# A change to a kernel

A Trainium2 kernel in raw Bass. Each change is traced through the code before it is run; then its result is given, and at the end why.

## The inputs

From the reference program:

~~~python
D_MODEL = 1024
BATCH = 1
SEQ = 256
DEPTH = 2
CHUNK = 64
N_MIXERS = 4
Q_BLOCK = 128
EPS = 1e-6
GMLP_CHUNK = 128
GMLP_WIDTH = 1024
GMLP_GROUPS = 8
GMLP_GROUP_DIM = GMLP_WIDTH // GMLP_GROUPS
DIFF_HEADS = 8
DIFF_HEAD_DIM = 64
DIFF_V_DIM = 2 * DIFF_HEAD_DIM
FOX_HEADS = 16
FOX_HEAD_DIM = 64
RNN_WIDTH = 1280
RNN_BLOCKS = 16
RNN_BLOCK_DIM = RNN_WIDTH // RNN_BLOCKS
RNN_CONV = 4
RGLRU_C = 8.0
D_FF = 2816
FFN_CONV = 3
REL_BUCKETS = 32
REL_MAX_DIST = 128
N_A = (DEPTH - 0 + N_MIXERS - 1) // N_MIXERS
N_B = (DEPTH - 1 + N_MIXERS - 1) // N_MIXERS
N_C = (DEPTH - 2 + N_MIXERS - 1) // N_MIXERS
N_D = (DEPTH - 3 + N_MIXERS - 1) // N_MIXERS
DEPTH_2 = 1
D_MIX = D_MODEL
MLA_HEADS = 8
MLA_NOPE = 64
MLA_ROPE = 32
MLA_V = 64
MLA_Q_RANK = 384
MLA_KV_RANK = 256
ROPE_BASE = 10000.0
MOBA_HEADS = 8
MOBA_HEAD_DIM = 64
MOBA_BLOCK = 256
MOBA_TOPK = 3
FFN_RES = 0.5
NEG_INF = -1e30
D_IN = sum(IN_SPLITS)
D_CAT = MLA_HEADS * MLA_V + MOBA_HEADS * MOBA_HEAD_DIM
def setup_inputs(seed=0):
    out = dict(first_inputs(seed))
    for name, value in second_inputs(seed + 1).items():
        if name != "x":
            out[name + "_2"] = value
    return out
def setup_inputs(seed=0):
    import zlib
    import numpy as np
    out = dict(_drawn_inputs(seed))
    spreads = {}
    factors = {'ffn_conv_b': 4.255,
     'ffn1_norm_2': 8.0,
     'mix_norm_2': 8.0,
     'mla_q_norm_2': 8.0,
     'mla_kv_norm_2': 8.0,
     'ffn2_norm_2': 23.134,
     'final_norm_2': 7.412}
    for name, (base, spread) in spreads.items():
        noise = np.random.default_rng([zlib.crc32(name.encode()), seed]).standard_normal(out[name].shape)
        drawn = base * np.exp(spread * noise) if base else spread * noise
        out[name] = __import__('jax').numpy.asarray(drawn.astype(out[name].dtype))
    for name, factor in factors.items():
        out[name] = (out[name] * factor).astype(out[name].dtype)
    return out
~~~

## The kernel

This version passes the check below. Parts that the changes do not touch are left out, as marked.

~~~python
import math
from contextlib import ExitStack
import concourse.bass as bass
from concourse import mybir
F32 = mybir.dt.float32
F32R = mybir.dt.float32r
I32 = mybir.dt.int32
ALU = mybir.AluOpType
ACT = mybir.ActivationFunctionType
AX_X = mybir.AxisListType.X
P = 128
T = 256
TT = T // P
D = 1024
KT = D // P
FF = 2816
NF = FF // P
W = 1024
RAWS = 5
RING = 8
EPS = 1e-6
NEG = -1.0e30
HEADS = 8
DIFF_D = 64
QD, RD = 96, 32
ROT = 64
Q_RANK, KV_RANK = 384, 256
SC = P + T
LAMBDA_INIT = 0.8 - 0.6 * math.exp(-0.3 * 1)
REL = 384
WARM = 6
GMLP = 0
FFN0 = GMLP + 3 * KT
DIFF = FFN0 + 3 * NF
FFN1 = DIFF + 4 * KT
FFN2 = FFN1 + 3 * NF
MIX = FFN2 + 3 * NF
FFN3 = MIX + 32
PANELS = FFN3 + 3 * NF
STARTS = [GMLP, FFN0, DIFF, FFN1, FFN2, MIX, FFN3, PANELS]
POST = (1, 2, 3, 4)
RESIDUAL = {5: 0.5, 6: 1.0, 7: 0.5}
C_LNG = 0
C_LNB = C_LNG + KT
C_QN = C_LNB + KT
C_KVN = C_QN + Q_RANK // P
C_SUB = C_KVN + KV_RANK // P
C_CONV = C_SUB + 1
N_PAR = C_CONV + 2 * NF * 8
K_ID, K_PERM, K_MASK, K_INV = 0, P, 2 * P, 2 * P + SC
N_CST = K_INV + 1
G_PRE, G_POST = 0, 8
def _ffn_order():
    seq = [("x", q) for q in range(4)]
    for f in range(2, NF):
        seq += [("g", f), ("u", f)]
        if 4 <= f < NF - 1:
            seq.append(("d", f - 4))
    return seq + [("d", f) for f in range(NF - 5, NF)]
FFN_ORDER = _ffn_order()
FFN_AT = {name: i for i, name in enumerate(FFN_ORDER)}
def build_program(nc, io):
    with ExitStack() as ctx:
        def sb(name, shape, dt=F32):
            return ctx.enter_context(nc.sbuf_tensor(name, shape, dt))
        def ps(name, shape):
            return ctx.enter_context(nc.psum_tensor(name, shape, F32))
        def sem(name):
            return ctx.enter_context(nc.semaphore(name))
        raw = sb("raw", [P, RAWS, W])
        WH = sb("w_high", [P, RING, W], F32R)
        WL = sb("w_low", [P, RING, W], F32R)
        h = sb("h", [P, TT, D])
        X2 = sb("x_parts", [P, KT, 2, T], F32R)
        AH = sb("a_high", [P, KT, T], F32R)
        AL = sb("a_low", [P, KT, T], F32R)
        c4h = sb("c4_high", [P, T], F32R)
        c4l = sb("c4_low", [P, T], F32R)
        gP = sb("gain_post", [P, D])
        gN = sb("gain_pre", [P, D])
        big1 = sb("big1", [P, 2048])
        big2 = sb("big2", [P, 2048])
        big3 = sb("big3", [P, HEADS * SC])
        w3 = sb("w3", [P, 3, 2 * 2 * SC])
        qk = sb("qk", [P, 2, 2, T])
        otk = sb("otk", [P, 2, TT, P])
        dist = sb("dist", [P, SC])
        cosk, sink, facq = (sb(n, [P, T]) for n in ("cosk", "sink", "facq"))
        krt, rot = sb("krt", [P, T]), sb("rot", [P, T])
        CRs, rkvs = sb("cr", [P, T]), sb("rkv", [P, T])
        par = sb("par", [P, N_PAR])
        cst = sb("cst", [P, N_CST])
        ones = sb("ones", [P, P])
        diag = sb("diag", [P, 4, P])
        rtc = sb("rtc", [P, 4])
        stdc = sb("stdc", [P, 4])
        eps = sb("eps", [P, 1])
        junk = sb("junk", [P, 40])
        ss1, ss2 = sb("ss1", [P, TT, 2]), sb("ss2", [P, TT, 2])
        bt1, sd1, rs1 = (sb(n, [P, TT]) for n in ("bt1", "sd1", "rs1"))
        bt, sd2, rs2 = (sb(n, [P, TT]) for n in ("bt", "sd2", "rs2"))
        g0 = sb("g0", [P, KT])
        lnst = sb("lnst", [P, TT, 2, 6])
        lnmv = sb("lnmv", [P, TT, 2])
        lnsd = sb("lnsd", [P, TT])
        lnr = sb("lnr", [P, TT])
        nm, sm, rs = (sb(n, [P, 2, 4]) for n in ("nm", "sm", "rs"))
        lamc = sb("lamc", [P, 2])
        ss = sb("ss", [P, TT, HEADS])
        ssd = sb("ssd", [P, TT, HEADS])
        ssr = sb("ssr", [P, TT, HEADS])
        lams = sb("lams", [P, 4])
        subg = sb("subg", [P, 1])
        lamrow = sb("lamrow", [P, 4, DIFF_D])
        posi = sb("posi", [P, T + TT], I32)
        posb = sb("posb", [P, 2, T + TT], I32)
        Y = ps("Y", [P, 4, 512])
        G = ps("G", [P, 4, 512])
        Z, PB = G[:, 2, :], G[:, 3, :]
        ident = cst[:, K_ID:K_ID + P]
        wa, wb, wc = (w3[:, i, :].rearrange("p (a b c) -> p a b c", a=2, b=2) for i in range(3))
        xn = w3[:, 1:3, :].rearrange("p a b -> p (a b)")[:, 0:TT * D].rearrange("p (t d) -> p t d", t=TT)
        posf = w3[:, 0, 0:3 * (T + TT)].rearrange("p (a b) -> p a b", a=3)
        vg = big1[:].rearrange("p (t c) -> p t c", t=TT)
        sg = big1[:].rearrange("p (k t) -> p k t", k=KT)
        u8 = big2[:].rearrange("p (k t) -> p k t", k=KT)
        xT = big2[:].rearrange("p (k t) -> p k t", k=KT)
        sqj = big2[:].rearrange("p (t d) -> p t d", t=TT)
        first2 = big1[:, 0:2 * 512].rearrange("p (t c) -> p t c", t=TT)
        wsT = big3[:, 0:D]
        off = big3[:, D:2 * D].rearrange("p (g t) -> p g t", g=KT)
        bsrow = big3[:, 2 * D:3 * D]
        bias = big3[:].rearrange("p (e c) -> p e c", e=HEADS)
        otok = big2[:].rearrange("p (t e d) -> p t e d", t=TT, e=HEADS)
        mobaV = big1[:, 0:1024].rearrange("p (t c) -> p t c", t=TT)
        mlaV = big1[:, 1024:2048].rearrange("p (t c) -> p t c", t=TT)
        qT = big2[:].rearrange("p (e t) -> p e t", e=HEADS)
        kT = big3[:, 0:2048].rearrange("p (e t) -> p e t", e=HEADS)
        craw = w3[:, 0, 0:5 * T].rearrange("p (k t) -> p k t", k=5)
        csq = w3[:, 1, 0:5 * T].rearrange("p (k t) -> p k t", k=5)
        CR, rkv = CRs[:], rkvs[:]
        relw = otk[:].rearrange("p a b c -> p (a b c)")[0:32, 0:HEADS + REL]
        lamp = otk[:, 1, :, 0:DIFF_D]
        relt = qk[:].rearrange("p a b c -> p (a b c)")[0:HEADS, 0:REL]
        CH = [AH[:, k, :] for k in range(4)] + [c4h[:]]
        CL = [AL[:, k, :] for k in range(4)] + [c4l[:]]
        def tok(t):
            return slice(t * P, (t + 1) * P)
        def half(c):
            return slice(c * 512, (c + 1) * 512)
        def x_half(part, t, c):
            return X2[:, 4 * c:4 * c + 4, part, tok(t)]
        def y_half(t, c):
            return Y[:, 2 * t + c, :].rearrange("p (j q) -> p j q", j=4)
        ld = [sem(f"landed{s}") for s in range(RAWS)]
        hi = sem("high_split")
        lo = sem("low_split")
        used = sem("panels_used")
        x_in = [sem(f"x_in{t}") for t in range(TT)]
        xt_in = [sem(f"xT_in{q}") for q in range(4)]
        g0_in, gn_in, gp_in = sem("gain_first_in"), sem("gain_pre_in"), sem("gain_post_in")
        par_in, cst_in, ws_in, rel_in, pos_in, lam_in, out_sem = (
            sem(n) for n in ("par_in", "cst_in", "ws_in", "rel_in", "pos_in", "lam_in", "out_stored"))
        consts = sem("consts_set")
        x0h, x0l, rs0_r, d0_r, r0_ps, r0_r = (
            sem(n) for n in ("x0_high", "x0_low", "rs0_r", "diag0_r", "spread0", "spread0_r"))
        fx_ps, fx_r, fx_T = sem("first_two_ps"), sem("first_two_r"), sem("first_two_turned")
        ws_masked, rowsum_r, off_r = sem("ws_masked"), sem("rowsum_r"), sem("off_r")
        relt_ps, relt_r, rel_wr, rel_rd, bias_r = (
            sem(n) for n in ("relt_ps", "relt_r", "rel_written", "rel_read", "bias_r"))
        pos_r, ang_r, sin_r, tab_r, dist_r = (sem(n) for n in ("pos_r", "ang_r", "sin_r", "tables_r", "dist_r"))
        lam_s, lam_e = sem("lam_sums"), sem("lam_exp")
        y_done, y_sq, yg_r, yb_r, y_std, h_r = (
            sem(n) for n in ("y_done", "y_squares", "y_gained", "yb_r", "y_std", "h_r"))
        h_sq0, h_sq1, bt_r, h_std, xn_r, xt_r, xh_r, xl_r, out_r = (
            sem(n) for n in ("h_squares0", "h_squares1", "bt_r", "h_std", "xn_r", "x_turned", "xh_r", "xl_r", "out_r"))
        tap2, taps, ac_r, pr, hh, hl = (
            sem(n) for n in ("tap2", "taps_r", "gated", "product", "hid_high", "hid_low"))
        v_ps, vg_r, mv_s, lnsd_r, vhat_r, u_sc, u_r, m_r, vp_r, s_r = (
            sem(n) for n in ("v_first", "vg_r", "mean_var", "lnsd_r", "vhat_r", "u_scaled", "u_r", "mixed_r", "vp_r", "s_r"))
        ah, al = sem("a_high_r"), sem("a_low_r")
        v_r, qk_r, sc_r, nm_r, ex_r, at_r, T_r, pt_r, pv_r, ov_r, ss_r, ot_r = (
            sem(n) for n in ("v_r", "qk_r", "scores_r", "negmax_r", "exp_r", "attn_r", "turned", "turned_r",
                             "pv_r", "ov_r", "ss_r", "out_turned"))
        ssd_r, on_r = sem("ssd_r"), sem("on_r")
        cu_r, csq_r, cms, cstd, cdiag, cbc, ch_r, cl_r, kr_ps, kr_r = (
# ... lines 187 to 190 left out
        scratch = nc.dram_tensor("rel_rows", [HEADS, 16 * REL], F32)
        scratch_ap = scratch.ap()
        block = ctx.enter_context(nc.Block())
        def linker(eng, s):
            n = [0]
            def link(ins):
                n[0] += 1
                ins.then_inc(s, 1)
                eng.wait_ge(s, n[0])
            return link
        Q_DONE = [(qu_ps, 1), (qu_ps, 2), (qu_ps, 3), (used, MIX + 21)]
        K_DONE = [(ku_ps, 1), (used, MIX + 22), (ku_ps, 2), (used, MIX + 23)]
        def seen_turns(a, m):
            return a if a < HEADS else HEADS + 2 * (a - HEADS) + m
        def quarter(b, t, c):
            return 4 * (b - 1) + 2 * t + c + 1
        def eighth(b, t):
            return 2 * (b - 1) + t + 1
# ... lines 209 to 211 left out
            def load(n):
                if n >= RAWS:
                    sp.wait_ge(lo, n - RAWS + 1)
                sp.dma_start(raw[:, n % RAWS, :], panels[n]).then_inc(ld[n % RAWS], 16)
            def gains(b):
                if b > 1:
                    sp.wait_ge(xn_r, 4 * (b - 1))
                sp.dma_start(gN[:], io["gains"][G_PRE + b:G_PRE + b + 1, :].to_broadcast([P, D])).then_inc(gn_in, 16)
                if b in POST:
                    if b > 1:
                        sp.wait_ge(h_r, 4 * (b - 1))
                    sp.dma_start(gP[:], io["gains"][G_POST + b - 1:G_POST + b, :].to_broadcast([P, D]))\
                        .then_inc(gp_in, 16)
            def x_part(q):
                sp.dma_start(xT[:, 2 * q:2 * q + 2, :], io["xT"][:, 2 * q:2 * q + 2, :]).then_inc(xt_in[q], 16)
# ... lines 227 to 246 left out
            def table_rows(a):
                src = bass.AP(scratch, P - 1 - 16 * a, [[REL - 1, 16], [16 * REL, HEADS], [1, T]])
                sp.dma_start(bias[16 * a:16 * a + 16, :, P:SC], src).then_inc(rel_rd, 16)
# ... lines 250 to 267 left out
        def _(pool):
            link = linker(pool, pc)
            g = nc.gpsimd
            g.memset(ones[:], 1.0)
            g.memset(eps[:], EPS).then_inc(consts, 1)
            pool.wait_ge(consts, 1)
# ... lines 274 to 315 left out
        def _(act):
            s = nc.scalar
            made = [0]
            def upto(last):
                for n in range(made[0], min(last, PANELS - 1) + 1):
                    if n >= RING:
                        act.wait_ge(used, n - RING + 1)
                    act.wait_ge(ld[n % RAWS], 16 * (n // RAWS) + 16)
                    s.copy(WH[:, n % RING, :], raw[:, n % RAWS, :]).then_inc(hi, 1)
                    made[0] = n + 1
            loads = [-1]
            def preload(func):
                loads[0] += 1
                s.activation(junk[:, loads[0]:loads[0] + 1], eps[:], func)
            def y_square(b, t, c):
                if c:
                    act.wait_ge(yg_r, quarter(b, t, 0))
                elif t == 0:
                    act.wait_ge(y_done, b)
                else:
                    act.wait_ge(used, STARTS[b])
                s.activation(sqj[:, t, half(c)], Y[:, 2 * t + c, :], ACT.Square,
                             accum_out=ss1[:, t, c:c + 1]).then_inc(y_sq, 1)
            def y_root(b, t):
                act.wait_ge(y_sq, quarter(b, t, 1))
                act.wait_ge(yb_r, eighth(b, t))
                s.activation(sd1[:, t:t + 1], ss1[:, t, 1:2], ACT.Sqrt, bias=bt1[:, t:t + 1], scale=1.0 / D)\
                    .then_inc(y_std, 1)
# ... lines 344 to 355 left out
            def x_high(b, t, c):
                act.wait_ge(xt_r, quarter(b, t, c))
                s.copy(x_half(0, t, c), y_half(t, c)).then_inc(xh_r, 1)
# ... lines 359 to 379 left out
            def first_two(ph, base):
                for t in range(TT):
                    if t == 0:
                        act.wait_ge(fx_ps, ph + 1)
                    else:
                        act.wait_ge(used, base + 4)
                    s.copy(first2[:, t, :], G[:, t, :]).then_inc(fx_r, 1)
                    upto(base + 7 + t)
# ... lines 388 to 392 left out
                def gap(left):
                    todo = min(target, PANELS - 1) + 1 - made[0]
                    upto(made[0] - 1 + -(-todo // left))
# ... lines 396 to 416 left out
            def ffn(ph, base, with_conv):
                upto(base + 4)
                first_two(ph, base)
                for f in range(NF):
                    c0 = C_CONV + (ph * NF + f) * 8
                    hidden(ph, base, f, (lambda c, c0=c0: par[:, c0 + c:c0 + c + 1]) if with_conv else None)
                preload(ACT.Sqrt)
                upto(base + 3 * NF + 2)
# ... lines 425 to 435 left out
            def turned_out(a, m):
                act.wait_ge(T_r, seen_turns(a, m) + 1)
                s.copy(wc[:, a % 2, 1 if a < HEADS else m, :], PB[:, 0:SC]).then_inc(pt_r, 1)
            act.dma_start(g0[:], io["gain_first"]).then_inc(g0_in, 16)
            act.wait_ge(consts, 1)
            def x0_high(q):
                act.wait_ge(xt_in[q], 16)
                for k in (2 * q, 2 * q + 1):
                    s.activation(X2[:, k, 0, :], xT[:, k, :], ACT.Copy, scale=g0[:, k:k + 1]).then_inc(x0h, 1)
# ... lines 445 to 473 left out
            def gate_u(k):
                act.wait_ge(u_sc, k + 1)
                s.activation(u8[:, 2 * k:2 * k + 2, :], u8[:, 2 * k:2 * k + 2, :], ACT.Gelu_apprx_tanh)\
                    .then_inc(u_r, 1)
            def high_s(k):
                act.wait_ge(s_r, k + 1)
                s.copy(AH[:, k, :], sg[:, k, :]).then_inc(ah, 1)
# ... lines 481 to 498 left out
            boundary(1, ACT.Gelu_apprx_tanh)
            ffn(0, FFN0, True)
            act.wait_ge(lam_s, 1)
            preload(ACT.Exp)
# ... lines 503 to 513 left out
            def squares_out(e):
                act.wait_ge(ov_r, e + 1)
                for t in range(TT):
                    last = s.activation(rot[:, t * P:(t + 1) * P], otok[:, t, e, :], ACT.Square,
                                        accum_out=ss[:, t, e:e + 1])
                return last
            def rms_out(first, end, n):
                preload(ACT.Sqrt)
                act.wait_ge(ac, n)
                s.activation(ssd[:, :, first:end], ss[:, :, first:end], ACT.Sqrt, bias=eps[:], scale=1.0 / P)\
                    .then_inc(ssd_r, 1)
            def high_head(e):
                act.wait_ge(ot_r, e + 1)
                s.activation(AH[:, e, :], G[:, e % 2, 0:T], ACT.Copy, scale=subg[:]).then_inc(ah, 1)
# ... lines 528 to 555 left out
            boundary(3, ACT.Gelu_apprx_tanh)
            ffn(1, FFN1, True)
            boundary(4, ACT.Silu)
            ffn(2, FFN2, False)
            B = MIX
# ... lines 561 to 580 left out
            def cast(a):
                act.wait_ge(ot_r, a + 1)
                s.copy(AH[:, a - 4 if a < 12 else a - 12, :], PB[:, 0:T]).then_inc(ah, 1)
            exps(8)
            turned_out(8, 0), turned_out(8, 1)
# ... lines 586 to 620 left out
        def _(dve):
# ... lines 622 to 624 left out
            def upto(last):
                for n in range(made[0], min(last, PANELS - 1) + 1):
                    dve.wait_ge(hi, n + 1)
                    v.tensor_tensor(WL[:, n % RING, :], raw[:, n % RAWS, :], WH[:, n % RING, :].bitcast(F32),
                                    ALU.subtract).then_inc(lo, 1)
                    made[0] = n + 1
            def y_gained(b, t, c):
                if c == 0:
                    dve.wait_ge(y_sq, quarter(b, t, 0))
                elif t == 0:
                    dve.wait_ge(gp_in, 16 * b)
                    dve.wait_ge(y_done, b)
                else:
                    dve.wait_ge(used, STARTS[b])
                v.tensor_tensor(xn[:, t, half(c)], Y[:, 2 * t + c, :], gP[:, half(c)], ALU.mult).then_inc(yg_r, 1)
            def y_half_mean(b, t):
                v.tensor_scalar(bt1[:, t:t + 1], ss1[:, t, 0:1], 1.0 / D, EPS, ALU.mult, ALU.add).then_inc(yb_r, 1)
            def h_add(b, t):
                dve.wait_ge(y_std, eighth(b, t))
                link(v.reciprocal(rs1[:, t:t + 1], sd1[:, t:t + 1]))
                dve.wait_ge(yg_r, quarter(b, t, 1))
                for c in range(2):
                    v.scalar_tensor_tensor(out=h[:, t, half(c)], in0=xn[:, t, half(c)], scalar=rs1[:, t:t + 1],
                                           in1=h[:, t, half(c)], op0=ALU.mult, op1=ALU.add).then_inc(h_r, 1)
            def h_plus_y(b, t):
                if t == 0:
                    dve.wait_ge(y_done, b)
                else:
                    dve.wait_ge(used, STARTS[b])
                for c in range(2):
                    v.scalar_tensor_tensor(out=h[:, t, half(c)], in0=Y[:, 2 * t + c, :], scalar=RESIDUAL[b],
                                           in1=h[:, t, half(c)], op0=ALU.mult, op1=ALU.add).then_inc(h_r, 1)
            def half_mean(b, t):
                dve.wait_ge(h_sq0, 2 * b + t + 1)
                v.tensor_scalar(bt[:, t:t + 1], ss2[:, t, 0:1], 1.0 / D, EPS, ALU.mult, ALU.add).then_inc(bt_r, 1)
            def x_normed(b, t):
                dve.wait_ge(h_std, 2 * b + t + 1)
                link(v.reciprocal(rs2[:, t:t + 1], sd2[:, t:t + 1]))
                if t == 0:
                    dve.wait_ge(gn_in, 16 * b)
                for c in range(2):
                    v.scalar_tensor_tensor(out=xn[:, t, half(c)], in0=h[:, t, half(c)], scalar=rs2[:, t:t + 1],
                                           in1=gN[:, half(c)], op0=ALU.mult, op1=ALU.mult)\
                        .then_inc(xn_r if b < 7 else out_r, 1)
            def x_low(b, t, c):
                dve.wait_ge(xh_r, quarter(b, t, c))
                v.tensor_tensor(x_half(1, t, c), y_half(t, c), x_half(0, t, c).bitcast(F32), ALU.subtract)\
                    .then_inc(xl_r, 1)
# ... lines 673 to 700 left out
            def spread(ap, n):
                return ap.unsqueeze(1).to_broadcast([ap.shape[0], n, ap.shape[1]])
# ... lines 703 to 706 left out
                def gap(left):
                    todo = min(target, PANELS - 1) + 1 - made[0]
                    upto(made[0] - 1 + -(-todo // left))
# ... lines 710 to 733 left out
            def ffn(ph, base, with_conv):
                upto(base + 8)
                for f in range(NF):
                    c0 = C_CONV + (ph * NF + f) * 8
                    hidden(ph, base, f, (lambda c, c0=c0: par[:, c0 + c:c0 + c + 1]) if with_conv else None)
                upto(base + 3 * NF + 2)
            def evac_qk(a, n_used, scale):
                g = a % 2 if a < HEADS else (a - 7) % 2
                dve.wait_ge(used, n_used)
                v.tensor_scalar(qk[:, a % 2, 0, :], G[:, g, 0:T], scale, None, ALU.mult)
                v.tensor_copy(qk[:, a % 2, 1, :], G[:, g, T:2 * T]).then_inc(qk_r, 1)
            def combine(a):
# ... lines 746 to 757 left out
                else:
                    link(v.tensor_tensor(out, src, spread(cst[:, K_MASK:K_MASK + SC], 2), ALU.add))
                v.tensor_reduce(nm[:, b, 0:2], out[:, :, 0:P], AX_X, ALU.max, negate=True)
                v.tensor_reduce(nm[:, b, 2:4], out[:, :, P:SC], AX_X, ALU.max, negate=True).then_inc(nm_r, 1)
            def weigh(a):
                b = a % 2
# ... lines 764 to 778 left out
            def x0_low(q):
                for k in (2 * q, 2 * q + 1):
                    dve.wait_ge(x0h, k + 1)
                    v.scalar_tensor_tensor(out=X2[:, k, 1, :], in0=xT[:, k, :], scalar=g0[:, k:k + 1],
                                           in1=X2[:, k, 0, :].bitcast(F32), op0=ALU.mult, op1=ALU.subtract)\
                        .then_inc(x0l, 1)
# ... lines 785 to 800 left out
            for t in range(TT):
                last = v.tensor_scalar(diag[:, t, :], ident, rs2[:, t:t + 1], None, ALU.mult)
            last.then_inc(rs0_r, 1)
            upto(7)
# ... lines 805 to 837 left out
            U_BANK = (2, 0, 1, 3)
            def scale_u(k):
                dve.wait_ge(used, KT + 2 * k + 2)
                v.tensor_tensor(u8[:, 2 * k:2 * k + 2, :], Y[:, U_BANK[k], :].rearrange("p (m t) -> p m t", m=2),
                                spread(rkvs[:], 2), ALU.mult).then_inc(u_sc, 1)
# ... lines 843 to 848 left out
            def gate(k):
                dve.wait_ge(u_r, k // 2 + 1)
                v.tensor_tensor(sg[:, k, :], sg[:, k, :], u8[:, k, :], ALU.mult).then_inc(s_r, 1)
            def a_low(k):
                dve.wait_ge(ah, k + 1)
                v.tensor_tensor(AL[:, k, :], sg[:, k, :], AH[:, k, :].bitcast(F32), ALU.subtract).then_inc(al, 1)
            def mixed_in(k0, k1):
                for k in range(k0, k1):
                    last = v.scalar_tensor_tensor(
                        out=sg[:, k, :].rearrange("p (n t) -> p n t", n=2),
                        in0=mixed[:, k, :].rearrange("p (n t) -> p n t", n=2),
                        scalar=par[:, C_LNG + k:C_LNG + k + 1], in1=spread(off[:, k, :], 2),
                        op0=ALU.mult, op1=ALU.add)
                last.then_inc(vp_r, 1)
                dve.wait_ge(vp_r, 1 if k1 < KT else 2)
# ... lines 864 to 883 left out
            v.tensor_scalar(subg[:], par[:, C_SUB:C_SUB + 1], 1.0 - LAMBDA_INIT, None, ALU.mult)
            ffn(0, FFN0, True)
            dve.wait_ge(lam_e, 1)
            v.scalar_tensor_tensor(out=lams[:, 0:1], in0=lams[:, 3:4], scalar=-LAMBDA_INIT, in1=lams[:, 2:3],
# ... lines 888 to 891 left out
            def head_values(e):
                dve.wait_ge(pv_r, e + 1)
                for t in range(TT):
                    last = v.tensor_scalar(otok[:, t, e, :], Z[:, T + t * P:T + (t + 1) * P],
                                           rs[:, e % 2, 2 * t:2 * t + 1], None, ALU.mult)
                last.then_inc(ov_r, 1)
            def inverse_rms(first, end, n):
                dve.wait_ge(ssd_r, n)
                link(v.reciprocal(ssr[:, :, first:end], ssd[:, :, first:end]))
            def norm_head(e):
                for t in range(TT):
                    last = v.tensor_scalar(otok[:, t, e, :], otok[:, t, e, :], ssr[:, t, e:e + 1], None, ALU.mult)
                last.then_inc(on_r, 1)
            def low_head(e):
                dve.wait_ge(ah, HEADS + e + 1)
                v.scalar_tensor_tensor(out=AL[:, e, :], in0=G[:, e % 2, 0:T], scalar=subg[:],
                                       in1=AH[:, e, :].bitcast(F32), op0=ALU.mult, op1=ALU.subtract).then_inc(al, 1)
# ... lines 909 to 937 left out
            for e in range(4, HEADS):
                low_head(e)
                upto(DIFF + min(29 + e, 34))
            upto(DIFF + 34)
            boundary(3)
            ffn(1, FFN1, True)
            boundary(4)
            ffn(2, FFN2, False)
            boundary(5)
            upto(MIX + 9)
            B = MIX
            for k in range(3):
                dve.wait_ge(used, B + 4 + 2 * k + 2)
                if k < 2:
                    v.tensor_copy(craw[:, 2 * k:2 * k + 2, :],
                                  G[:, 2 + k, :].rearrange("p (m t) -> p m t", m=2)).then_inc(cu_r, 1)
                    upto(B + 11 + 2 * k)
                else:
                    v.tensor_copy(craw[:, 4, :], Y[:, 0, 0:T])
                    v.tensor_copy(krt[:], Y[:, 0, T:2 * T]).then_inc(cu_r, 1)
            for k in range(5):
                dve.wait_ge(ch_r, k + 1)
                col = (C_QN + k) if k < 3 else (C_KVN + k - 3)
                v.scalar_tensor_tensor(out=CL[k], in0=craw[:, k, :], scalar=par[:, col:col + 1],
                                       in1=CH[k].bitcast(F32), op0=ALU.mult, op1=ALU.subtract).then_inc(cl_r, 1)
            upto(B + 14)
            dve.wait_ge(dist_r, 1)
            evac_qk(8, B + 12, DIFF_D ** -0.5)
            dve.wait_ge(cstd, 1)
            link(v.reciprocal(rtc[:], stdc[:]))
            for t in range(4):
                last = v.tensor_scalar(diag[:, t, :], ident, rtc[:, t:t + 1], None, ALU.mult)
            last.then_inc(cdiag, 1)
            dve.wait_ge(tab_r, 1)
            dve.wait_ge(kr_ps, 1)
            v.tensor_tensor(rot[ROT:P, :], Y[ROT:P, 3, 0:T], sink[ROT:P, :], ALU.mult)
            link(v.tensor_tensor(krt[ROT:P, :], krt[ROT:P, :], cosk[ROT:P, :], ALU.mult))
            v.tensor_tensor(krt[ROT:P, :], krt[ROT:P, :], rot[ROT:P, :], ALU.add).then_inc(kr_r, 1)
            combine(8)
            upto(B + 16)
            evac_qk(9, B + 14, DIFF_D ** -0.5)
            dve.wait_ge(cbc, 1)
            v.tensor_tensor(CR, facq[:], PB[:, 0:T], ALU.mult)
            v.tensor_copy(rkv[0:64, :], PB[0:64, T:2 * T]).then_inc(cb_r, 1)
            dve.wait_ge(cb_r, 1)
            weigh(8)
            upto(B + 17)
            def outs(a):
                dve.wait_ge(pv_r, a + 1)
                dve.wait_ge(at_r, a + 1)
                for m in range(2):
                    for t in range(TT):
                        last = v.tensor_scalar(otk[:, a % 2, t, 64 * m:64 * m + 64],
                                               Z[:, T + t * P + 64 * m:T + t * P + 64 * m + 64],
                                               rs[:, a % 2, 2 * t + m:2 * t + m + 1], None, ALU.mult)
                last.then_inc(ov_r, 1)
            def low_out(a):
                dve.wait_ge(ah, HEADS + a + 1)
                k = a - 4 if a < 12 else a - 12
                v.tensor_tensor(AL[:, k, :], PB[:, 0:T], AH[:, k, :].bitcast(F32), ALU.subtract).then_inc(al, 1)
            def queries(u):
                dve.wait_ge(*Q_DONE[u])
                v.tensor_tensor(qT[:, 2 * u:2 * u + 2, :], G[:, (7 + u) % 2, :].rearrange("p (m t) -> p m t", m=2),
                                spread(CR, 2), ALU.mult).then_inc(qt_r, 1)
            def keys(u):
                dve.wait_ge(*K_DONE[u])
                v.tensor_tensor(kT[0:64, 2 * u:2 * u + 2, :],
                                G[0:64, (11 + u) % 2, :].rearrange("p (m t) -> p m t", m=2),
                                spread(rkv[0:64, :], 2), ALU.mult).then_inc(mk_r, 1)
            combine(9)
            upto(B + 19)
            evac_qk(10, B + 16, DIFF_D ** -0.5)
            outs(8)
            weigh(9)
            combine(10)
            low_out(8)
            upto(B + 21)
            evac_qk(11, B + 18, DIFF_D ** -0.5)
            outs(9)
            weigh(10)
            combine(11)
            low_out(9)
            upto(B + 22)
            queries(0)
            outs(10)
            weigh(11)
            queries(1)
            low_out(10)
            upto(B + 24)
            queries(2)
            outs(11)
            queries(3)
            upto(B + 25)
            keys(0)
            low_out(11)
            keys(1)
            combine(12)
            keys(2)
            keys(3)
            upto(B + 26)
            weigh(12)
            upto(B + 31)
            for a in range(12, 16):
                if a < 15:
                    combine(a + 1)
                if a > 12:
                    low_out(a - 1)
                upto(B + min(20 + a, 34))
                outs(a)
                if a < 15:
                    weigh(a + 1)
            low_out(15)
            upto(B + 35)
            boundary(6)
            ffn(3, FFN3, False)
            boundary(7)
        @block.tensor
        def _(pe):
            mm = nc.tensor.matmul
            def ready(n):
                pe.wait_ge(lo, n + 1)
            def product(out, j, c, w, xh, xl, first, last, skip=False):
                mm(out, WH[:, j, c:c + w], xh, start=first, stop=False, skip_group_check=skip)
                mm(out, WH[:, j, c:c + w], xl, start=False, stop=False, skip_group_check=skip)
                return mm(out, WL[:, j, c:c + w], xh, start=False, stop=last, skip_group_check=skip)
            def tile_out(n, out):
                ready(n)
                for k in range(KT):
                    last = product(out, n % RING, k * P, P, X2[:, k, 0, :], X2[:, k, 1, :], k == 0, k == KT - 1)
                last.then_inc(used, 1)
            def values(b, n, q, out, t):
                ready(n)
                j = n % RING
                for k2 in range(2):
                    k = 2 * q + k2
                    if b:
                        pe.wait_ge(xl_r, quarter(b, t, k // 4))
                    else:
                        pe.wait_ge(x0l, k + 1)
                    hic, loc = WH[:, j, half(k2)], WL[:, j, half(k2)]
                    xh, xl = X2[:, k, 0, tok(t)], X2[:, k, 1, tok(t)]
                    mm(out, xh, hic, start=k == 0, stop=False)
                    mm(out, xh, loc, start=False, stop=False)
                    last = mm(out, xl, hic, start=False, stop=k == KT - 1)
                return last
            def rows(n, slot, t, first, last):
                ready(n)
                j = n % RING
                xh, xl = AH[:, slot, tok(t)], AL[:, slot, tok(t)]
                for x, w, start, stop in ((xh, WH, first, False), (xl, WH, False, False), (xh, WL, False, last)):
                    for c in range(2):
                        end = mm(Y[:, 2 * t + c, :], x, w[:, j, half(c)], start=start, stop=stop)
                if t == 1:
                    end.then_inc(used, 1)
                return end
            def warm(n):
                for _ in range(n):
                    mm(PB[:, 0:P], ones[:], ident, start=True, stop=True)
            def turn_x(b, t, c):
                pe.wait_ge(xn_r, quarter(b, t, c))
                for j in range(4):
                    last = nc.tensor.transpose(Y[:, 2 * t + c, j * P:(j + 1) * P],
                                               xn[:, t, (4 * c + j) * P:(4 * c + j + 1) * P], ident)
                last.then_inc(xt_r, 1)
            def tail(end, slots, before=None):
                before = before or {}
                def part(i, t):
                    if (i, t) in before:
                        before[i, t]()
                    return rows(end - 5 + i, slots[i], t, False, i == 4)
                for i in range(4):
                    part(i, 0)
                part(0, 1)
                part(4, 0).then_inc(y_done, 1)
                for i in range(1, 4):
                    part(i, 1)
                part(4, 1)
            def first_four(b, out, done=None):
                n = STARTS[b]
                turn_x(b, 0, 0), turn_x(b, 0, 1)
                for p in range(4):
                    if p == 3:
                        turn_x(b, 1, 0)
                    last = values(b, n + p, p, out[0], 0)
                if done is not None:
                    last.then_inc(done, 1)
                turn_x(b, 1, 1)
                for p in range(4):
                    last = values(b, n + p, p, out[1], 1)
                    last.then_inc(used, 1)
            def value_panels(b, p0, ts):
                n = STARTS[b]
                for p in range(p0, p0 + 4):
                    for t in ts:
                        last = values(b, n + p, p // 2, G[:, 2 * t + p % 2, :], t)
                        if t == 1:
                            last.then_inc(used, 1)
                return last
            def ffn(ph, base, b):
                def out(f, m):
                    return G[:, (f + 2) % 4, m * T:(m + 1) * T]
                def hidden_seen(f):
                    pe.wait_ge(hl, ph * NF + f + 1)
                def turn_first(t):
                    pe.wait_ge(fx_r, 2 * ph + t + 1)
                    for m in range(2):
                        for f in range(2):
                            j = (2 * m + f) * P
                            last = nc.tensor.transpose(out(f, m)[:, tok(t)], first2[:, t, j:j + P], ident)
                    return last
                warm(WARM)
                first_four(b, [G[:, 0, :], G[:, 1, :]], fx_ps)
                turn_first(0)
                for i, (kind, f) in enumerate(FFN_ORDER[4:-5]):
                    n = base + 4 + i
                    if (kind, f) == ("u", 2):
                        turn_first(1).then_inc(fx_T, 1)
                    if kind == "d":
                        hidden_seen(f)
                        rows(n, f % KT, 0, f == 0, False)
                        rows(n, f % KT, 1, f == 0, False)
                    else:
                        if kind == "g" and f >= 4:
                            pe.wait_ge(taps if ph < 2 else pr, ph * NF + f - 3)
                        elif kind == "g" and f == 3:
                            pe.wait_ge(fx_r, 2 * ph + 2)
                        tile_out(n, out(f, 0 if kind == "g" else 1))
                last = range(NF - 5, NF)
                tail(base + 3 * NF, [f % KT for f in last],
                     {(i, 0): (lambda f=f: hidden_seen(f)) for i, f in enumerate(last)})
            def scores(a):
                b = a % 2
                if a < 12:
                    pe.wait_ge(qk_r, a + 1)
                for m in range(2):
                    if a < 12:
                        out = Y[:, 2 * b + m, :]
                        q, k = qk[64 * m:64 * m + 64, b, 0, :], qk[64 * m:64 * m + 64, b, 1, :]
                    else:
                        out = Y[:, m, :] if a == 12 else G[:, m, :]
                        q, k = qT[:, 2 * (a - 12) + m, :], kT[:, 2 * (a - 12) + m, :]
                    mm(out[:, 0:P], q[:, 0:P], k[:, 0:P], start=True, stop=True)
                    last = mm(out[:, P:SC], q[:, P:T], k[:, :], start=True, stop=True)
                last.then_inc(sc_r, 1)
            def turn(a, m):
                if a < HEADS:
                    pe.wait_ge(at_r, a + 1)
                else:
                    pe.wait_ge(ex_r, a + 1)
                if seen_turns(a, m):
                    pe.wait_ge(pt_r, seen_turns(a, m))
                if a >= 10 and m == 0:
                    pe.wait_ge(al, HEADS + (12 if a == 12 else a - 1))
                src = wc[:, a % 2, 0, :] if a < HEADS else wb[:, a % 2, m, :]
                for c in range(3):
                    last = nc.tensor.transpose(PB[:, c * P:(c + 1) * P], src[:, c * P:(c + 1) * P], ident)
                last.then_inc(T_r, 1)
            def weigh_values(a, m):
                pe.wait_ge(pt_r, seen_turns(a, m) + 1)
                if a and m == 0:
                    pe.wait_ge(ov_r, a)
                if a < HEADS:
                    at, vals, c0, w = wc[:, a % 2, 1, :], vg[:, :, a * P:(a + 1) * P], 0, P
                else:
                    V, e = (mobaV, 2 * (a - 8) + m) if a < 12 else (mlaV, 2 * (a - 12) + m)
                    at, vals, c0, w = wc[:, a % 2, m, :], V[:, :, e * 64:(e + 1) * 64], 64 * m, 64
                mm(Z[:, T + c0:T + c0 + w], at[:, 0:P], vals[:, 0, :], start=True, stop=True)
                mm(Z[:, T + P + c0:T + P + c0 + w], at[:, P:2 * P], vals[:, 0, :], start=True, stop=False)
                last = mm(Z[:, T + P + c0:T + P + c0 + w], at[:, 2 * P:3 * P], vals[:, 1, :], start=False, stop=True)
                if a < HEADS or m == 1:
                    last.then_inc(pv_r, 1)
            pe.wait_ge(consts, 1)
            value_panels(0, 0, (0, 1))
            pe.wait_ge(rel_in, 16)
            mm(Y[0:HEADS, 3, 0:REL], relw[:, 0:HEADS], relw[:, HEADS:HEADS + REL], start=True, stop=True)\
                .then_inc(relt_ps, 1)
            value_panels(0, 4, (0,)).then_inc(v_ps, 1)
            pe.wait_ge(rs0_r, 1)
            for t in range(TT):
                last = mm(Y[:, 2, t * P:(t + 1) * P], ones[:], diag[:, t, :], start=True, stop=True)
            last.then_inc(r0_ps, 1)
            value_panels(0, 4, (1,))
            pe.wait_ge(ws_masked, 1)
            for c in range(2):
                last = mm(Y[:, c, :], ones[:], wsT[:, half(c)], start=True, stop=True)
            last.then_inc(rowsum_r, 1)
            pe.wait_ge(r0_r, 1)
            for k in range(KT):
                if k == 2:
                    pe.wait_ge(off_r, 1)
                if k == 6:
                    pe.wait_ge(vhat_r, 1)
                    for g in range(KT):
                        for n in range(TT):
                            last = mm(G[:, g // 2, (g % 2) * T + n * P:(g % 2) * T + (n + 1) * P],
                                      vg[:, n, g * P:(g + 1) * P], wsT[:, g * P:(g + 1) * P], start=True, stop=True)
                        if g % 2 == 1:
                            last.then_inc(m_r, 1)
                tile_out(GMLP + 8 + k, Y[:, (2, 0, 1, 3)[k // 2], (k % 2) * T:(k % 2 + 1) * T])
            def gated(k):
                pe.wait_ge(al, k + 1)
            pe.wait_ge(u_r, 3)
            for k in range(3):
                gated(k)
                rows(GMLP + 16 + k, k, 0, k == 0, False)
            pe.wait_ge(u_r, 4)
            for k in range(3):
                rows(GMLP + 16 + k, k, 1, k == 0, False)
            tail(FFN0, range(3, KT), {(i, 0): (lambda k=3 + i: gated(k)) for i in range(5)})
            ffn(0, FFN0, 1)
            warm(WARM)
            turn_x(2, 0, 0), turn_x(2, 0, 1)
            for p in range(4):
                if p == 3:
                    turn_x(2, 1, 0)
                values(2, DIFF + p, p // 2, G[:, p % 2, :], 0)
            turn_x(2, 1, 1)
            value_panels(2, 0, (1,))
            value_panels(2, 4, (0,)).then_inc(v_ps, 1)
            value_panels(2, 4, (1,))
            for k in range(HEADS):
                if k >= 2:
                    pe.wait_ge(qk_r, k - 1)
                else:
                    pe.wait_ge(v_r, k + 1)
                for m in range(2):
                    tile_out(DIFF + 8 + 2 * k + m, G[:, k % 2, m * T:(m + 1) * T])
                if k >= 2:
                    turn(k - 2, 0)
                if k == 1:
                    pe.wait_ge(v_r, 4)
                if k >= 1:
                    scores(k - 1)
                if k >= 2:
                    weigh_values(k - 2, 0)
            def head_out(e):
                pe.wait_ge(on_r, e + 1)
                if e >= 2:
                    pe.wait_ge(al, HEADS + e - 1)
                else:
                    pe.wait_ge(qk_r, HEADS)
                for t in range(TT):
                    last = nc.tensor.transpose(G[:, e % 2, t * P:(t + 1) * P], otok[:, t, e, :], ident)
                last.then_inc(ot_r, 1)
            def head_split(e):
                pe.wait_ge(al, HEADS + e + 1)
            def head_rows(e, t):
                head_split(e)
                rows(DIFF + 24 + e, e, t, e == 0, False)
            scores(7)
            head_out(0), head_out(1)
            turn(6, 0)
            pe.wait_ge(nm_r, HEADS - 1)
            head_rows(0, 0)
            weigh_values(6, 0)
            head_out(2)
            head_rows(1, 0)
            head_rows(2, 0)
            turn(7, 0)
            head_out(3)
            pe.wait_ge(nm_r, HEADS)
            head_rows(0, 1)
            weigh_values(7, 0)
            head_rows(1, 1)
            head_rows(2, 1)
            tail(FFN1, range(3, HEADS),
                 {(0, 0): lambda: head_split(3),
                  (1, 0): lambda: (head_out(4), head_out(5), head_split(4)),
                  (2, 0): lambda: (head_out(6), head_split(5)),
                  (3, 0): lambda: (head_out(7), head_split(6)),
                  (4, 0): lambda: head_split(7)})
            ffn(1, FFN1, 3)
            ffn(2, FFN2, 4)
            B = MIX
            warm(WARM)
            first_four(5, [G[:, 0, :], G[:, 1, :]])
            for k in range(6):
                tile_out(B + 4 + k, (G[:, 2, :], G[:, 3, :], Y[:, 0, :])[k // 2][:, (k % 2) * T:(k % 2 + 1) * T])
            def column_sums():
                pe.wait_ge(csq_r, 3)
                for t in range(TT):
                    for c0, ks in ((4, range(3)), (6, range(3, 5))):
                        for k in ks:
                            last = mm(Z[:, c0 + t:c0 + t + 1], csq[:, k, t * P:(t + 1) * P], ones[:, 0:1],
                                      start=k == ks[0], stop=k == ks[-1])
                last.then_inc(cms, 1)
                pe.wait_ge(cu_r, 3)
                mm(Y[:, 3, 0:T], cst[:, K_PERM:K_PERM + P], krt[:], start=True, stop=True).then_inc(kr_ps, 1)
            def column_factors():
                pe.wait_ge(cdiag, 1)
                for t in range(4):
                    last = mm(PB[:, t * P:(t + 1) * P], ones[:], diag[:, t, :], start=True, stop=True)
                last.then_inc(cbc, 1)
            def moba_pair(j):
                if j < 2:
                    pe.wait_ge(v_r, 6 - j)
                else:
                    pe.wait_ge(qk_r, HEADS + j - 1)
                for m in range(2):
                    tile_out(B + 10 + 2 * j + m, G[:, (j + 1) % 2, m * T:(m + 1) * T])
            def mla_q(u):
                if u == 0:
                    pe.wait_ge(cl_r, 5)
                if u < 2:
                    pe.wait_ge(qk_r, 11 + u)
                else:
                    pe.wait_ge(qt_r, u - 1)
                for m in range(2):
                    for k in range(3):
                        blk = 3 * (2 * u + m) + k
                        n = B + 18 + blk // 8
                        if blk % 8 == 0:
                            ready(n)
                        last = product(G[:, (7 + u) % 2, m * T:(m + 1) * T], n % RING, blk % 8 * P, P,
                                       CH[k], CL[k], k == 0, k == 2)
                        if blk % 8 == 7:
                            last.then_inc(used, 1)
                if u < 3:
                    last.then_inc(qu_ps, 1)
            def mla_k(u):
                if u < 2:
                    pe.wait_ge(qt_r, u + 3)
                else:
                    pe.wait_ge(mk_r, u - 1)
                n = B + 21 + u // 2
                if u % 2 == 0:
                    ready(n)
                for m in range(2):
                    for k in range(2):
                        last = product(G[:, (11 + u) % 2, m * T:(m + 1) * T], n % RING,
                                       ((u % 2 * 2 + m) * 2 + k) * P, P, CH[3 + k], CL[3 + k],
                                       k == 0, k == 1)
                last.then_inc(used if u % 2 == 1 else ku_ps, 1)
            def mla_v():
                n = B + 23
                ready(n)
                j = n % RING
                for t in range(TT):
                    pe.wait_ge(mk_r, 3 + t)
                    for k in range(2):
                        xh, xl = CH[3 + k][:, tok(t)], CL[3 + k][:, tok(t)]
                        hic, loc = WH[:, j, half(k)], WL[:, j, half(k)]
                        mm(G[:, 1 - t, :], xh, hic, start=k == 0, stop=False)
                        mm(G[:, 1 - t, :], xh, loc, start=False, stop=False)
                        last = mm(G[:, 1 - t, :], xl, hic, start=False, stop=k == 1)
                last.then_inc(used, 1)
            def pair_out(a):
                pe.wait_ge(ov_r, a + 1)
                if a in (11, 15):
                    pe.wait_ge(al, HEADS + a)
                else:
                    pe.wait_ge(pt_r, seen_turns(a + 1, 1) + 1)
                for t in range(TT):
                    last = nc.tensor.transpose(PB[:, t * P:(t + 1) * P], otk[:, a % 2, t, :], ident)
                last.then_inc(ot_r, 1)
            def out_split(k):
                pe.wait_ge(al, 2 * HEADS + k + 1)
            def out_rows(k):
                out_split(k)
                for t in range(TT):
                    rows(B + 24 + k, (k + 4) % KT, t, k == 0, False)
            moba_pair(0)
            column_sums()
            scores(8)
            moba_pair(1)
            column_factors()
            pe.wait_ge(cb_r, 1)
            turn(8, 0), scores(9), turn(8, 1), weigh_values(8, 0), moba_pair(2), weigh_values(8, 1)
            turn(9, 0), scores(10), turn(9, 1), weigh_values(9, 0), pair_out(8), moba_pair(3), weigh_values(9, 1)
            turn(10, 0), scores(11), turn(10, 1), weigh_values(10, 0), pair_out(9), mla_q(0), weigh_values(10, 1)
            turn(11, 0), mla_q(1), turn(11, 1), weigh_values(11, 0), pair_out(10), mla_q(2), weigh_values(11, 1)
            mla_q(3), mla_k(0), pair_out(11), mla_k(1)
            pe.wait_ge(mk_r, 1)
            pe.wait_ge(kt_rot, 1)
            scores(12)
            mla_k(2), mla_k(3), mla_v()
            pe.wait_ge(nm_r, 13)
            out_rows(0)
            pe.wait_ge(mlav_r, 2)
            for a in range(12, 15):
                turn(a, 0)
                pe.wait_ge(nm_r, a + 1)
                scores(a + 1)
                turn(a, 1)
                weigh_values(a, 0)
                if a > 12:
                    pair_out(a - 1)
                if a < 14:
                    out_rows(a - 11)
                weigh_values(a, 1)
            turn(15, 0), turn(15, 1)
            weigh_values(15, 0)
            pair_out(14)
            weigh_values(15, 1)
            tail(FFN3, [(k + 4) % KT for k in range(3, 8)],
                 {(0, 0): lambda: out_split(3),
                  (1, 0): lambda: out_split(4),
                  (2, 0): lambda: out_split(5),
                  (3, 0): lambda: (pair_out(15), out_split(6)),
                  (4, 0): lambda: out_split(7)})
            ffn(3, FFN3, 6)
def _feature_panels(w):
    k, n = w.shape
    return w.reshape(k // P, P, n // P, P).transpose(2, 1, 0, 3).reshape(n // P, P, k)
def _token_panels(w):
    k, n = w.shape
    return w.reshape(k // 256, 2, P, n // 512, 512).transpose(0, 3, 2, 1, 4).reshape(-1, P, W)
def _row_panels(w):
    return w.reshape(-1, P, W)
def _ffn_panels(gate, up, down):
    import numpy as np
    first = np.concatenate([gate[:, 0:2 * P], up[:, 0:2 * P]], axis=1)
    parts = {"x": _token_panels(first), "g": _feature_panels(gate), "u": _feature_panels(up), "d": _row_panels(down)}
    return np.stack([parts[kind][f] for kind, f in FFN_ORDER])
def _mix_panels(w_in, w_uq, w_ukv, w_out):
    import numpy as np
    c = _feature_panels(w_in[:, 0:Q_RANK + KV_RANK])
    kr = _feature_panels(np.tile(w_in[:, 640:672], (1, 4)))
    mv = _token_panels(w_in[:, 1696:2208])
    mq, mk = _feature_panels(w_in[:, 672:1184]), _feature_panels(w_in[:, 1184:1696])
    pairs = np.stack([mq, mk], axis=1).reshape(8, P, W)
    heads = w_uq.reshape(3, P, HEADS, QD)
    heads = np.concatenate([heads, heads[..., ROT + RD // 2:], heads[..., ROT:ROT + RD // 2]], axis=3)
    uq = heads.transpose(1, 2, 0, 3).reshape(P, 3, W).transpose(1, 0, 2)
    uk = w_ukv.reshape(2, P, 2, 4, P).transpose(2, 1, 3, 0, 4).reshape(2, P, W)
    uv = w_ukv.reshape(2, P, HEADS, 2, 64)[:, :, :, 1].transpose(1, 0, 2, 3).reshape(1, P, W)
    out = _row_panels(w_out)
    return np.concatenate([mv, c, kr, pairs, uq, uk, uv, out[4:], out[:4]])
def _cols(v):
    return v.reshape(-1, P).T
def _buckets():
    import numpy as np
    rel = np.arange(REL) - (T - 1)
    n = np.abs(rel)
    nf = np.maximum(n, 1).astype(np.float32)
    large = 8 + (np.log(nf / np.float32(8)) / np.float32(math.log(16)) * np.float32(8)).astype(np.int32)
    return np.where(rel > 0, 16, 0) + np.where(n < 8, n, np.minimum(large, 15))
# ... lines 1475 to 1490 left out
def kernel(**inputs):
# ... lines 1492 to 1534 left out
    io = {k[3:]: nc.dram_tensor(k, v.shape, mybir.dt.from_np(v.dtype), kind="ExternalInput").ap()
          for k, v in arrays.items()}
    io["out"] = nc.dram_tensor("out_y", (T, D), F32, kind="ExternalOutput").ap()
# ... lines 1538 to 1542 left out
~~~

## The check

Each version is built for the chip and then run in the instruction-level simulator with its race detector on. The run must end, and the outputs must be finite and agree with the reference within bounds. A version can fail by a data race, a semaphore race, a deadlock, NaN or inf, wrong values, a read of memory that it has not written, or a refusal by the build. The simulator fills memory that was never written with NaN and refuses most reads of bytes that still belong to an earlier tile. The race detector takes semaphore waits and drains, with what follows from them, as order. Queue order serves between TensorE's matmuls and transposes, except in the row-tile case below; on another engine it does not order a compute instruction's write after an earlier compute instruction's read, whatever the distance. It also counts as data races, when nothing orders them, two engines on one PSUM bank and 32-partition quadrant, reads included; two matmuls from different row tiles of one tiling mode into one bank and quadrant; and two Pool instructions in which different Q7 cores both read or both write the same 16 partitions, the cores being counted from each operand's start partition. A wait on an engine's compute instruction covers its earlier compute instructions. Most reads of SBUF or PSUM bytes last written under another tensor's name are refused, padding included.

## Change 1, to the kernel above

~~~diff
--- before.py
+++ after.py
@@ -28,7 +28,6 @@
 SC = P + T
 LAMBDA_INIT = 0.8 - 0.6 * math.exp(-0.3 * 1)
 REL = 384
-WARM = 6
 GMLP = 0
 FFN0 = GMLP + 3 * KT
 DIFF = FFN0 + 3 * NF
@@ -1090,9 +1089,6 @@
                 if t == 1:
                     end.then_inc(used, 1)
                 return end
-            def warm(n):
-                for _ in range(n):
-                    mm(PB[:, 0:P], ones[:], ident, start=True, stop=True)
             def turn_x(b, t, c):
                 pe.wait_ge(xn_r, quarter(b, t, c))
                 for j in range(4):
@@ -1145,7 +1141,6 @@
                             j = (2 * m + f) * P
                             last = nc.tensor.transpose(out(f, m)[:, tok(t)], first2[:, t, j:j + P], ident)
                     return last
-                warm(WARM)
                 first_four(b, [G[:, 0, :], G[:, 1, :]], fx_ps)
                 turn_first(0)
                 for i, (kind, f) in enumerate(FFN_ORDER[4:-5]):
@@ -1245,7 +1240,6 @@
                 rows(GMLP + 16 + k, k, 1, k == 0, False)
             tail(FFN0, range(3, KT), {(i, 0): (lambda k=3 + i: gated(k)) for i in range(5)})
             ffn(0, FFN0, 1)
-            warm(WARM)
             turn_x(2, 0, 0), turn_x(2, 0, 1)
             for p in range(4):
                 if p == 3:
@@ -1309,7 +1303,6 @@
             ffn(1, FFN1, 3)
             ffn(2, FFN2, 4)
             B = MIX
-            warm(WARM)
             first_four(5, [G[:, 0, :], G[:, 1, :]])
             for k in range(6):
                 tile_out(B + 4 + k, (G[:, 2, :], G[:, 3, :], Y[:, 0, :])[k // 2][:, (k % 2) * T:(k % 2 + 1) * T])
~~~

### Trace

1. The hunks in order.
   - Hunk 1 deletes the constant `WARM = 6`.
   - Hunk 2 deletes the helper `warm(n)`. Its body writes `PB[:, 0:P]`, which is G bank 3, columns 0 to 127, all four quadrants. It reads `ones` and `ident`.
   - Hunk 3 deletes `warm(WARM)` at the head of the tensor block's `ffn`, so it goes from phases 0, 1, 2 and 3.
   - Hunk 4 deletes the call before `turn_x(2, 0, 0)`.
   - Hunk 5 deletes the call before `first_four(5, ...)`.
   - In all, 6 × 6 = 36 matmuls leave the TensorE queue. No semaphore, shape or index is altered.

2. Names. Does a use of `warm` or `WARM` remain? The tensor block is printed whole from `mm = nc.tensor.matmul` to `ffn(3, FFN3, 6)`. Its calls were in `ffn`, before `turn_x(2, 0, 0)` and before `first_four(5, ...)`, and all three are deleted. `WARM` had no other printed use. Parts of other blocks and of the host code are left out and are not guessed at.

3. Semaphores. The deleted line is `mm(PB[:, 0:P], ones[:], ident, start=True, stop=True)`, with no `.then_inc` and no wait before it. Every count therefore stays. `y_done` still gets one increment per tail from `part(4, 0).then_inc(y_done, 1)`. `used` still rises once per panel. In `first_four`, the four `last.then_inc(used, 1)` give base+1 to base+4, and ScalarE's `act.wait_ge(used, base + 4)` is met as before. No wait loses its producer, so no new deadlock or ambiguous wait arises.

4. Data. Does anything read warm's result in bank 3? After the call in `ffn`, `first_four` writes banks 0 and 1, and ScalarE's `first_two` reads only `G[:, t, :]` for t = 0, 1. Bank 3 is first written by `turn_first(0)`: `out(f, m)` with f = 1 gives (1+2)%4 = 3, at m = 0 columns 0 to 127 and at m = 1 columns 256 to 383. `turn_first(1)` fills columns 128 to 255 and 384 to 511, and is followed by `fx_T`. Nothing needs warm to have filled those bytes. A middle trip, f = 5, is bank 3 again; `tile_out` overwrites with `start` at k = 0 after the wait for `taps` or `pr`. The body of `hidden` is left out, but warm's columns hold nothing but a transient overwritten by the turns.

5. Block 2. After the deleted call, `values(2, DIFF + p, p // 2, G[:, p % 2, :], 0)` writes banks 0 and 1. `value_panels(2, 0, (1,))` then writes `G[:, 2 * t + p % 2, :]`, that is banks 2 and 3, with `start=k == 0` for the first contribution. Whole 512-column banks are written before `v_r` evacuation. Later reads of `PB` in `turned_out` take `PB[:, 0:SC]`, all 384 columns made by the three transposes of `turn`.

6. Block 5. After `first_four(5, ...)`, `tile_out(B + 4 + k, ...)` for k = 2, 3 writes G bank 3 columns 0 to 255 and 256 to 511, each starting with `start=True`. VectorE's `craw` copy waits for `used` at B+8, after both.

7. Accumulation bits. The Trainium skill's PSUM page says a first matmul clears the bits of the whole bank over the quadrants written, and a matmul without it adds where the bit is set. Did any bank 3 group count on warm's clearing? The groups in steps 4 to 6 open with their own start. `weigh_values` has a `start=False`, but in `Z`, bank 2, behind its own `start=True` in the same columns. Matmuls into `PB` in `column_factors` all use `start=True, stop=True`. Transposes into bank 3 stand alone. The down products accumulate in Y with `start` at f == 0 or k == 0. No group depends on warm.

8. Ordering. Could warm have separated two conflicting instructions? Its neighbours are the tail's `rows` and then `turn_x`, both 128-row operations on Y. `turn_x` is guarded by `pe.wait_ge(xn_r, quarter(b, t, c))`. The half-array row tiles of `scores` (64m) and the 32-row relative-bias matmul end far earlier. The Trainium skill's TensorE page says matmuls start and finish in program order. Removing bank 3 writes can only remove bank conflicts there.

9. Operand readiness. Did warm bring in a wait for `ident`? It had none. The first remaining reader of `ident` on TensorE in `ffn(0)` is `turn_x(1, 0, 0)`, well after `pe.wait_ge(rs0_r, 1)`, whose producer on VectorE itself read `ident`. `ones` is covered by `pe.wait_ge(consts, 1)`.

10. Effect on the clock. The Trainium skill's TensorE page ties activity only to clock rate, so speed may drop while values stay. No fault was found. The riskiest place is bank 3's first use in each phase with warm's clearing gone; it is closed by `turn_first` writing both halves and by `start=k == 0` or `k == 0` in `values` and `tile_out`. The forecast is a pass.

Verdict before the run: it passes the check (chance of passing: 97 in 100).

### Result

The version passed the check. It also gave the right result on a Trainium2 chip.

## Why change 1 passed

A near version deadlocked:

~~~text
DeadlockException: Deadlock detected!
simulate(): machine quiescent with 54 timeline(s) still parked — deadlock:
  core 0 I-1039: parked on SemWait { wait: SyncWait { sync_type: semaphore, id: 160, ant_name: Some("x_turned"), wait_mode: sem_ge_imm, wait_value: Some(1), wait_reg: None }, receive_overhead_ns: 8 }
  core 0 I-133: parked on SemWait { wait: SyncWait { sync_type: semaphore, id: 106, ant_name: Some("low_split"), wait_mode: sem_ge_imm, wait_value: Some(29), wait_reg: None }, receive_overhead_ns: 0 }
[cut]
~~~

From that version to this one:

~~~diff
--- before.py
+++ after.py
@@ -1142,5 +1142,5 @@
                             last = nc.tensor.transpose(out(f, m)[:, tok(t)], first2[:, t, j:j + P], ident)
                     return last
-                    first_four(b, [G[:, 0, :], G[:, 1, :]], fx_ps)
+                first_four(b, [G[:, 0, :], G[:, 1, :]], fx_ps)
                 turn_first(0)
                 for i, (kind, f) in enumerate(FFN_ORDER[4:-5]):
~~~

The deleted matmuls wrote only `PB[:, 0:P]` and carried no increment. Nothing read their result. In `ffn`, bank 3 is next written by `turn_first`, and `tile_out` there opens with `k == 0` as its start. In block 2 `values` starts its bank with `start=k == 0`, and in block 5 `tile_out` restarts it. By the skill's PSUM page such a first matmul clears the bits itself, so no group needed warm's clearing.

The easiest thing to break was the line after the deleted call in `ffn`: `first_four(b, [G[:, 0, :], G[:, 1, :]], fx_ps)`. It must stay in the body of `ffn`. In the near version it stands at the depth of `return last`, inside `turn_first` and after the return, so it never runs. Then no `turn_x` of block 1 is issued.

I-1039 waits for `x_turned` at 1. That is likely `x_high(1, 0, 0)`, since `quarter(1, 0, 0)` is 1 and only `turn_x` raises it. TensorE would go straight to `turn_first(0)` and wait for `fx_r`, which needs `fx_ps` from the skipped call. I-133, on `low_split` at 29, fits `load(33)`, as 33 - 5 + 1 = 29; likely, as the message names no engine. This follows from the code's own indentation and waits.

The trace in hindsight. The forecast was right. Step 3 decided it for the semaphores, and steps 4 to 7 for the data; together they close the real risks, since step 3 counts `first_four` as still issuing its four `used` increments.

Step 8 is false where it says the row tiles of `scores` "end far earlier". `scores(0)` to `scores(7)` are issued after the deleted call before `turn_x(2, 0, 0)`, and `scores(8)` to `scores(11)` after the one before `first_four(5, ...)`. The outcome does not rest on it.

The recount of 36 matmuls holds: four phases of `ffn` plus two calls, times 6. Step 4 touches the left-out body of `hidden`; the pass settles that doubt for the simulator, and the right result on the chip agrees for that run.

To carry over. When warm-up matmuls are deleted, check that nothing reads their result and that every later group in their bank opens with its own start. Also check that the line after a removed call keeps its block, above all after a nested function's `return`.
